# A change to a kernel

A Trainium2 kernel in raw Bass. Each change is traced through the code before it is run; then its result is given, and at the end why.

## The inputs

From the reference program:

~~~python
D_MODEL = 1024
BATCH = 1
SEQ = 256
DEPTH = 2
HEAD_DIM = 64
N_HEADS = D_MODEL // HEAD_DIM
N_HEADS_A = N_HEADS // 2
N_KV_A = N_HEADS_A // 4
N_HEADS_B = N_HEADS - N_HEADS_A
D_FF = 4 * D_MODEL
GRID_W = 64
AXIAL_THETA = 10000.0
ROPE_THETA = 500000.0
ROPE_DIM = HEAD_DIM // 4
BLOCK_Q = 128
DILATED_PATTERNS = ((128, 1), (512, 4), (2048, 16))
NORM_EPS = 1e-6
NEG_INF = -1e30
QA_W = N_HEADS_A * HEAD_DIM
KVA_W = N_KV_A * HEAD_DIM
QB_W = N_HEADS_B * HEAD_DIM
IN_W = QA_W + 2 * KVA_W + 3 * QB_W
MIX_W = QA_W + QB_W
D_FF_2 = 2816
D_MIX = D_MODEL
A_HEADS = 4
A_DIM = A_HEADS * HEAD_DIM
CHUNK = 128
B_GROUPS = 4
B_DIM = B_GROUPS * HEAD_DIM
B_CONV = 3
C_HEADS = 8
C_DIM = C_HEADS * HEAD_DIM
C_CONV = 4
RG_C = 8.0
IN_COLS = 2 * A_DIM + 3 * B_DIM + 2 * C_DIM
ALPHA = (2.0 * DEPTH) ** 0.25
BETA = (8.0 * DEPTH) ** -0.25
LN_EPS = 1e-5
_first_inputs = second_inputs
_narrow_inputs = second_inputs
_drawn_inputs = setup_inputs
def setup_inputs(seed=0):
    out = dict(first_inputs(seed))
    for name, value in second_inputs(seed + 1).items():
        if name != "x":
            out[name + "_2"] = value
    return out
def setup_inputs(seed=0):
    import zlib
    import numpy as np
    out = dict(_drawn_inputs(seed))
    spreads = {}
    factors = {'q_norm': 3.995, 'k_norm': 4.423, 'out_norm_a': 2.757, 'out_norm_b': 2.938}
    for name, (base, spread) in spreads.items():
        noise = np.random.default_rng([zlib.crc32(name.encode()), seed]).standard_normal(out[name].shape)
        drawn = base * np.exp(spread * noise) if base else spread * noise
        out[name] = __import__('jax').numpy.asarray(drawn.astype(out[name].dtype))
    for name, factor in factors.items():
        out[name] = (out[name] * factor).astype(out[name].dtype)
    return out
~~~

## The kernel

This version passes the check below. Parts that the changes do not touch are left out, as marked.

~~~python
import math
from contextlib import ExitStack
import concourse.bass as bass
import numpy as np
from concourse import mybir
P = 128
SEQ, D, DEPTH, HD = 256, 1024, 2, 64
T = SEQ // P
KD = D // P
FF1, FF2 = 4096, 2816
NHA, NKV, NHB = 8, 2, 8
GROUP = NHA // NKV
IN_W = 2304
QKA = (NHA + NKV) * HD
VA0 = QKA
QB0 = VA0 + NKV * HD
VB0 = QB0 + 2 * NHB * HD
SCALE = HD ** -0.5
RMS_EPS, LN_EPS = 1e-6, 1e-5
ALPHA = (2.0 * DEPTH) ** 0.25
AH, CONV_B, CONV_C, CT = 4, 3, 4, 4
RG_C = 8.0
RING, CW = 3, 2048
BLK = CW // KD
NI1, NI2 = FF1 // BLK, FF2 // BLK
WIN = IN_W // BLK
OUT1 = [2, 2, 2, 2]
OUT2 = [2, 1, 1, 1, 1, 2]
MLP0 = WIN + len(OUT1)
CH1 = MLP0 + 2 * NI1
FFN = 3 * NI2
CH2 = 2 * FFN + WIN + len(OUT2)
# ... lines 33 to 36 left out
ZORDER = [7, 8, 0, 1, 5, 6, 2, 3, 4]
# ... lines 38 to 40 left out
M_CONV, M_CB, M_BA, M_BI, M_LAM = 0, 16, 20, 24, 28
M_SC, M_SGB = 32, 38
NM = 42
MX0 = LN0 + DEPTH * N2
NCOL = MX0 + DEPTH * NM
WARM = 16
ORD1, ORD2, ORDP = 68, 101, 6
HEADS = [0, 4, 1, 5, 2, 6, 3, 7] + list(range(8, 16))
# ... lines 49 to 63 left out
ROWS = [
# ... lines 65 to 70 left out
NROWS = [DEPTH * C1, DEPTH * N2, DEPTH * NM + KD]
LAST_LN = LN0 - N2 + 2 * KD
def program(nc, ins, out):
    f32, f32r, i32 = mybir.dt.float32, mybir.dt.float32r, mybir.dt.int32
    bf16 = mybir.dt.bfloat16
    ALU, ACT, AX = mybir.AluOpType, mybir.ActivationFunctionType, mybir.AxisListType
    ds = bass.ds
    ctx = ExitStack()
    with ctx:
        def sb(name, shape, dt=f32):
            return ctx.enter_context(nc.sbuf_tensor(name, shape, dt))
        def sem(name):
            return ctx.enter_context(nc.semaphore(name))
# ... lines 84 to 133 left out
        sp = sb("sp", [P, 4, DEPTH * CT])
        def part(tensor, n, width):
            return tensor[:, :, :].rearrange("p a b -> p (a b)")[:, n * width:(n + 1) * width]
        W4 = CT * SEQ
# ... lines 138 to 160 left out
        def mixed(at, n=1):
            if at < 6:
                return [h[:, at * SEQ:(at + n) * SEQ] for h in (h_hi_flat, h_lo_flat)]
            return [a[:, at - 6:at - 6 + n, :].rearrange("p a b -> p (a b)") for a in (a_hi, a_lo)]
        acc = ctx.enter_context(nc.psum_tensor("acc", [P, 4, 512], f32))
        work = ctx.enter_context(nc.psum_tensor("work", [P, 4, 512], f32))
        def turned_bank(e):
            return (acc if e < 2 else work)[:, e % 2, :]
# ... lines 169 to 198 left out
        def turned_value(norm, bank):
            return norm * 8 + (3, 4, 7, 8)[bank]
        BASE2 = DEPTH * CH1
        def g1(l, c):
            return l * CH1 + c
        def g2(l, c):
            return l * CH2 + (BASE2 + c)
        def round1(l, c):
            return l * (CH1 // RING) + (c // RING + 1)
        def round2(l, c):
            return l * (CH2 // RING) + (BASE2 // RING + c // RING + 1)
        block = ctx.enter_context(nc.Block())
        @block.sync
        def _(sp_):
# ... lines 213 to 217 left out
            def slot_free(g):
                sp_.wait_ge(lo_done, g + 1)
                sp_.sem_inc(passed_sp, 1)
            def load(g, slot, src, k):
                slot_free(g)
                sp_.dma_start(raw[:, slot, :].rearrange("p (k n) -> p k n", k=k), src).then_inc(loaded[slot], 16)
            def wide(name, l, at):
                return ins[name][ds(l, 1), :, ds(at, BLK)].rearrange("o (k p) n -> p (o k) n", p=P)
            def tall(name, l, at, k):
                return ins[name][ds(l, 1), ds(at, k * P), :].rearrange("o (k p) n -> p (o k) n", p=P)
            with sp_.Fori(0, DEPTH) as l:
# ... lines 229 to 240 left out
                load(g1(l, CH1 - 1), (CH1 - 1) % RING, tall("w_mlp_out", l, (NI1 - 1) * BLK, 2), 2)
            def ffn(l, f, cb):
                m = l * 2 + f
                load(g2(l, cb), 0, wide("ffn_w_gate_2", m, 0), KD)
                load(g2(l, cb + 1), 1, wide("ffn_w_up_2", m, 0), KD)
                with sp_.Fori(0, NI2 - 1) as it:
                    i = it + 1
                    load(g2(l, cb + 2) + it * 3, 2, wide("ffn_w_gate_2", m, i * BLK), KD)
                    load(g2(l, cb + 3) + it * 3, 0, wide("ffn_w_up_2", m, i * BLK), KD)
                    load(g2(l, cb + 4) + it * 3, 1, tall("ffn_w_down_2", m, it * BLK, 2), 2)
                load(g2(l, cb + FFN - 1), 2, tall("ffn_w_down_2", m, (NI2 - 1) * BLK, 2), 2)
            with sp_.Fori(0, DEPTH) as l:
# ... lines 253 to 255 left out
                for j, k in enumerate(OUT2):
                    c = FFN + WIN + j
                    slot_free(g2(l, c))
                    sp_.dma_start(raw[:, c % RING, 0:k * D].rearrange("p (k n) -> p k n", k=k),
                                  tall("w_out_2", l, KORDER2[sum(OUT2[:j])] * P, k)).then_inc(loaded[c % RING], 16)
                ffn(l, 1, FFN + WIN + len(OUT2))
            for c in range(2):
# ... lines 263 to 272 left out
        def _(pool):
            n_order = [0]
            def link(ins_, base=0):
                n_order[0] += 1
                ins_.then_inc(pool_order, 1)
                pool.wait_ge(pool_order, base + n_order[0])
                pool.sem_inc(passed_pool, 1)
            def lo_part(g, slot):
                pool.wait_ge(hi_done, g + 1)
                pool.wait_ge(lo_done, g + 3)
                nc.gpsimd.tensor_tensor(w_lo[:, slot, :], raw[:, slot, :], w_hi[:, slot, :].bitcast(f32), ALU.subtract)\
                    .then_inc(lo_done, 1)
# ... lines 285 to 317 left out
            def lower(norm):
                for k in range(KD):
                    pool.wait_ge(aT_hi, norm * KD + (k + 1))
                    nc.gpsimd.tensor_tensor(a_lo[:, k, :], affine[k % 4], a_hi[:, k, :].bitcast(f32), ALU.subtract)\
                        .then_inc(aT_lo, 1)
            def affine_rows(norm, t, base, n_gb):
                pool.wait_ge(gb_loaded, n_gb)
                pool.wait_ge(xn_ready[t], (norm - 2 * DEPTH) * 2 + 2)
                link(nc.gpsimd.tensor_tensor(xn[:, t, :], xn[:, t, :], g_bc[:, :], ALU.mult), base)
                nc.gpsimd.tensor_tensor(xn[:, t, :], xn[:, t, :], b_bc[:, :], ALU.add).then_inc(x_affine, 1)
            def affine_and_scale(norm, base, n_gb):
                for t in range(T):
                    pool.wait_ge(xT, norm * 8 + (6 + 2 * t))
                    affine_rows(norm, t, base, n_gb)
                    pool.wait_ge(x_affine, (norm - 2 * DEPTH) * T + (t + 1))
                    pool.sem_inc(passed_pool, 1)
                    nc.gpsimd.tensor_scalar(x_tok[:, t, :], xn[:, t, :], ALPHA, None, ALU.mult).then_inc(x_scaled, 1)
            def load_gb(row):
                pool.dma_start(g_bc[:, :], ins["ln_g_2"][ds(row, 1), :].rearrange("o n -> (o n)").partition_broadcast(P))\
                    .then_inc(gb_loaded, 16)
                pool.dma_start(b_bc[:, :], ins["ln_b_2"][ds(row, 1), :].rearrange("o n -> (o n)").partition_broadcast(P))\
                    .then_inc(gb_loaded, 16)
# ... lines 340 to 342 left out
            with pool.Fori(0, DEPTH) as l:
# ... lines 344 to 360 left out
                nc.gpsimd.affine_select(out=sgu_rows[:, :, :], in_=sgu_rows[:, :, :], pattern=[[0, AH], [-1, P]],
                                        compare_op=ALU.is_ge, fill=0.0, base=0, channel_multiplier=1).then_inc(sgu_masked, 1)
                lower(norm0)
                affine_and_scale(norm0, base, gb + 32)
                load_gb(l * 3 + 1)
                for j in POOL2:
                    lo_part(l * CH2 + (BASE2 + FFN + j), j % RING)
                lower(norm0 + 1)
                affine_and_scale(norm0 + 1, base, gb + 64)
                load_gb(l * 3 + 2)
                assert n_order[0] - base0 == ORDP, n_order[0] - base0
            affine_rows(5 * DEPTH, 0, (DEPTH - 1) * ORDP, DEPTH * 96 + 16)
        @block.scalar
        def _(act):
            def width(c, outs, at):
                return outs[c - at] * D if at <= c < at + len(outs) else CW
            def split_hi(g, rnd, slot, w=CW):
                act.wait_ge(loaded[slot], rnd * 16)
                act.wait_ge(used, g + 1)
                nc.scalar.activation(w_hi[:, slot, 0:w], raw[:, slot, 0:w], ACT.Copy).then_inc(hi_done, 1)
            def split1(l, c, it=0):
                if c < CH1 + 2:
                    split_hi(g1(l, c) + it * 6, round1(l, c) + it * 2, c % RING)
            def split2(l, c, it=0):
                if c < CH2 + 2:
                    split_hi(g2(l, c) + it * 3, round2(l, c) + it, c % RING, width(c, OUT2, FFN + WIN))
            def sum_squares(norm):
                for t in range(T):
                    act.wait_ge(x_done, norm * 4 + (2 * t + 2))
                    nc.scalar.activation(xn[:, t, :], x_tok[:, t, :], ACT.Square,
                                         accum_out=ss[:, t:t + 1]).then_inc(sq_sum, 1)
            def turned_ln(norm):
                for k in range(KD):
                    act.wait_ge(affine_done, (norm - 2 * DEPTH) * KD + (k + 1))
                    nc.scalar.activation(a_hi[:, k, :], affine[k % 4], ACT.Copy).then_inc(aT_hi, 1)
            def normalise0(norm):
                act.wait_ge(tile0_sums, (norm - 2 * DEPTH) * 2)
                nc.scalar.activation(xn[:, 0, :], x_tok[:, 0, :], ACT.Identity, bias=0.0, scale=1.0,
                                     accum_out=shift[:, 2:3]).then_inc(tile0_stat, 1)
                act.wait_ge(mean_ready, norm - 2 * DEPTH)
                nc.scalar.activation(xn[:, 0, :], x_tok[:, 0, :], ACT.Square, bias=shift[:, 1:2],
                                     accum_out=shift[:, 3:4]).then_inc(tile0_stat, 1)
                act.wait_ge(shift_ready, norm - 2 * DEPTH)
                for n in range(2):
                    half = slice(n * 512, (n + 1) * 512)
                    nc.scalar.activation(xn[:, 0, half], x_tok[:, 0, half], ACT.Identity, bias=shift[:, 0:1], scale=rstd[:, 0:1])\
                        .then_inc(xn_ready[0], 1)
            def turned(norm, gain):
                for k in range(KD):
                    if k % 2 == 0:
                        act.wait_ge(xT, turned_value(norm, k // 2))
                    nc.scalar.activation(a_hi[:, k, :], work_flat[:, k * SEQ:(k + 1) * SEQ], ACT.Identity, bias=0.0,
                                         scale=cols[:, ds(gain + k, 1)]).then_inc(aT_hi, 1)
            def evac_proj(l, c):
                act.wait_ge(used, g1(l, c) + 4)
                if c == 0:
                    act.wait_ge(rstd_ready, l + 1)
                for t in range(T):
                    last = nc.scalar.activation(proj[:, t, c * BLK:(c + 1) * BLK], work[:, c % 2, t * BLK:(t + 1) * BLK],
                                                ACT.Identity, bias=0.0, scale=rstd[:, t:t + 1])
                last.then_inc(proj_ready, 1)
            def attend(l, e):
                act.wait_ge(nmax_ready, l * 16 + (e + 1))
                if e >= 2:
                    act.wait_ge(pT_ps, l * 16 + (e - 1))
                for t in range(T):
                    src = work[:, 2 + e % 2, t * SEQ:(t + 1) * SEQ] if e < NHA else masked[:, e % 2, t * SEQ:(t + 1) * SEQ]
                    last = nc.scalar.activation(prob[:, e % 2, t * SEQ:(t + 1) * SEQ], src, ACT.Exp,
                                                bias=nmax[:, HEADS[e], t:t + 1], scale=SCALE if e < NHA else 1.0,
                                                accum_out=rsum[:, HEADS[e], t:t + 1])
                last.then_inc(exp_done, 1)
            def evac_pT(l, e):
                act.wait_ge(pT_ps, l * 16 + (e + 1))
                if e >= 2:
                    act.wait_ge(pv_done, l * 16 + (e - 1))
                nc.scalar.activation(probT[:, e % 2, :], turned_bank(e), ACT.Copy).then_inc(pTB, 1)
            def y_squares(l, half):
                for t in range(T):
                    act.wait_ge(y_ready, l * 4 + (2 * half + t + 1))
                    nc.scalar.activation((sqs, rope_a)[half][:, t, 0:512], y_tok[:, t, half * 512:half * 512 + 512], ACT.Square,
                                         accum_out=ssy[:, 2 * half + t:2 * half + t + 1]).then_inc(y_sq, 1)
            def y_hi(l, k):
                act.wait_ge(yT_ps, l * 2 + (k // 4 + 1))
                nc.scalar.activation(a_hi[:, k, :], acc_flat[:, (4 + k % 4) * SEQ:(5 + k % 4) * SEQ], ACT.Identity, bias=0.0,
                                     scale=cols[:, ds(l * C1 + (2 * KD + k), 1)]).then_inc(yT_hi, 1)
# ... lines 446 to 448 left out
            with act.Fori(0, DEPTH) as l:
# ... lines 450 to 452 left out
                for kind, n in PLAN1:
                    if kind == "chunk":
                        evac_proj(l, n)
                    elif kind == "split":
                        split1(l, n)
                    elif kind == "ropeA":
                        act.wait_ge(proj_ready, l * WIN + 3)
# ... lines 460 to 469 left out
                    elif kind == "score":
                        if n >= NHA + 2:
                            evac_pT(l, n - 2)
                        attend(l, n)
                    elif kind == "turn" and n >= NHA + NHB - 2:
                        evac_pT(l, n)
                    elif kind == "yhi":
                        y_hi(l, n)
                split1(l, WIN + RING)
                y_squares(l, 0)
                y_squares(l, 1)
                split1(l, WIN + 1 + RING)
                split1(l, WIN + 2 + RING)
                sum_squares(l * 2 + 1)
                turned(l * 2 + 1, l * C1 + KD)
                split1(l, WIN + 3 + RING)
                def relu_u(l, i):
                    if not (isinstance(i, int) and i == 0):
                        act.wait_ge(h1_sq, l * NI1 + i)
                    nc.scalar.activation(relu[:, :], work[:, 0, :], ACT.Relu).then_inc(relu_done, 1)
                def hidden_hi(l, i, slot):
                    act.wait_ge(h1_sq, l * NI1 + i + 1)
                    nc.scalar.activation(h_hi[:, slot, :], hid[:, :], ACT.Copy).then_inc(h1_hi, 1)
                act.wait_ge(used, g1(l, MLP0) + 4)
                relu_u(l, 0)
                split1(l, MLP0 + 3)
                hidden_hi(l, 0, 0)
                def mlp_body(it, guard):
                    for j in range(3):
                        i, c = it * 3 + (1 + j), MLP0 + 1 + 2 * j
                        last = c + 6 * guard
                        act.wait_ge(used, g1(l, c) + it * 6 + 4)
                        relu_u(l, i)
                        split1(l, c + 3, it)
                        hidden_hi(l, i, (1 + j) % 3)
                        if last + 4 < CH1 + 2:
                            split1(l, c + 4, it)
                with act.Fori(0, (NI1 - 1) // 3 - 1) as it:
                    mlp_body(it, 0)
                mlp_body((NI1 - 1) // 3 - 1, (NI1 - 1) // 3 - 1)
            sum_squares(2 * DEPTH)
            act.wait_ge(lam_abs, 1)
            nc.scalar.activation(sp[:, 1, :], sp[:, 0, :], ACT.Exp, scale=-1.0).then_inc(lam_exp, 1)
            def ffn(l, f, cb):
                def silu(i):
                    if not (isinstance(i, int) and i == 0):
                        act.wait_ge(h2_f, (l * 2 + f) * NI2 + i)
                    nc.scalar.activation(relu[:, :], work[:, 0, :], ACT.Silu).then_inc(silu_done, 1)
                def hidden_hi(i, slot):
                    act.wait_ge(h2_f, (l * 2 + f) * NI2 + i + 1)
                    nc.scalar.activation(h_hi[:, slot, :], hid[:, :], ACT.Copy).then_inc(h2_hi, 1)
                act.wait_ge(used, g2(l, cb) + 4)
                silu(0)
                split2(l, cb + 3)
                split2(l, cb + 4)
                hidden_hi(0, 0)
                def body(it, last):
                    i, c = it + 1, cb + 2
                    act.wait_ge(used, g2(l, c) + it * 3 + 4)
                    silu(i)
                    for n in (3, 4, 5):
                        if n == 5:
                            if not last:
                                act.wait_ge(used, g2(l, c) + it * 3 + 6)
                            hidden_hi(i, int(last))
                        if not last or c + 3 * (NI2 - 2) + n < cb + FFN + 2:
                            split2(l, c + n, it)
                with act.Fori(0, NI2 - 2) as it:
                    body(it, False)
                body(NI2 - 2, True)
            with act.Fori(0, DEPTH) as l:
                norm0 = l * 3 + (2 * DEPTH + 1)
                mx = l * NM + MX0
                turned_ln(norm0 - 1)
                split2(l, 2)
                ffn(l, 0, 0)
                normalise0(norm0)
                turned_ln(norm0)
                split2(l, FFN + 2)
                for j in range(WIN):
                    c = FFN + j
# ... lines 551 to 565 left out
                    elif j < 8:
                        nc.scalar.activation((bg, cgt)[j - 6], bank, ACT.Copy).then_inc(z_done, 1)
                    split2(l, c + RING)
                    if j == 2:
                        for n in range(2):
# ... lines 571 to 602 left out
        def _(dve):
            order = {"n": 0, "base": 0}
            def step(ins_):
                order["n"] += 1
                ins_.then_inc(dve_order, 1)
                return order["n"]
            def after(n):
                dve.wait_ge(dve_order, order["base"] + n)
            def link(ins_):
                after(step(ins_))
            def width(c, outs, at):
                return outs[c - at] * D if at <= c < at + len(outs) else CW
            def split_lo(g, slot, w=CW):
                dve.wait_ge(hi_done, g + 1)
                nc.vector.tensor_tensor(w_lo[:, slot, 0:w], raw[:, slot, 0:w], w_hi[:, slot, 0:w].bitcast(f32), ALU.subtract)\
                    .then_inc(lo_done, 1)
            def split1(l, c, it=0):
                split_lo(g1(l, c) + it * 6, c % RING)
            def split2(l, c, it=0):
                split_lo(g2(l, c) + it * 3, c % RING, width(c, OUT2, FFN + WIN))
            def rsqrt(dst, src, n, scale, eps):
                v, y, h, b = (nwt[:, r, 0:n] for r in range(4))
                link(nc.vector.tensor_scalar(v, src, scale, eps, ALU.mult, ALU.add))
                nc.vector.tensor_scalar(y.bitcast(i32), v.bitcast(i32), -0.5, float(0x5f3759df), ALU.mult, ALU.add)
                link(nc.vector.tensor_scalar(h, v, -0.5, None, ALU.mult))
                for turn in range(3):
                    link(nc.vector.tensor_tensor(b, y, y, ALU.mult))
                    link(nc.vector.tensor_tensor(b, b, h, ALU.mult))
                    last = nc.vector.scalar_tensor_tensor(dst if turn == 2 else y, b, 1.5, y, ALU.add, ALU.mult)
                    if turn < 2:
                        link(last)
                return last
            def turned(norm, gain):
                for k in range(KD):
                    dve.wait_ge(aT_hi, norm * KD + (k // 2 * 2 + 2))
                    nc.vector.scalar_tensor_tensor(a_lo[:, k, :], work_flat[:, k * SEQ:(k + 1) * SEQ], cols[:, ds(gain + k, 1)],
                                                   a_hi[:, k, :].bitcast(f32), ALU.mult, ALU.subtract).then_inc(aT_lo, 1)
            def turned_ln(norm, gain, bias):
                for k in range(KD):
                    if k % 2 == 0:
                        dve.wait_ge(xT, turned_value(norm, k // 2))
                    if k >= 4:
                        dve.wait_ge(aT_lo, norm * KD + (k - 3))
                    nc.vector.tensor_scalar(affine[k % 4], work_flat[:, k * SEQ:(k + 1) * SEQ], cols[:, ds(gain + k, 1)],
                                            cols[:, ds(bias + k, 1)], ALU.mult, ALU.add).then_inc(affine_done, 1)
            def quarter_ready(norm, g, q):
                if q < 3:
                    dve.wait_ge(sums, (norm - 1) * 3 + (q + 1))
                else:
                    dve.wait_ge(used, g + 4)
            def residual(norm, g, factor):
                for q in range(4):
                    t, n = q // 2, q % 2
                    x = x_tok[:, t, n * 512:(n + 1) * 512]
                    quarter_ready(norm, g, q)
                    nc.vector.scalar_tensor_tensor(x, acc[:, q, :], factor[:, t:t + 1], x, ALU.mult, ALU.add).then_inc(x_done, 1)
# ... lines 659 to 717 left out
            nc.vector.tensor_copy(cols[:, LN0:NCOL], tabs[:, DEPTH * C1:DEPTH * C1 + NCOL - LN0]).then_inc(cols_ready, 1)
            dve.wait_ge(cols_ready, 3)
            at = DEPTH * C1 + NCOL - LN0
            nc.vector.tensor_copy(cols[:, LAST_LN:LAST_LN + KD], tabs[:, at:at + KD]).then_inc(cols_ready, 1)
            lam = cols[:, MX0:MX0 + DEPTH * NM].rearrange("p (l m) -> p l m", m=NM)[:, :, M_LAM:M_LAM + CT]
            sv = [sp[:, n, :].rearrange("p (l m) -> p l m", m=CT) for n in range(4)]
            dve.wait_ge(x_loaded, 16 * T)
            dve.sem_inc(x_done, 4)
            split1(0, 0)
            setup = 0
            def rope_global(l):
                for t in range(T):
                    dve.wait_ge(qk_sq, l * T + (t + 1))
                    link(nc.vector.tensor_reduce(ssA[:, t * 10:(t + 1) * 10], sqs[:, t, :].rearrange("p (h d) -> p h d", d=HD),
                                                 AX.X, ALU.add))
                link(rsqrt(rstdA[:, :], ssA[:, :], 20, 1.0 / HD, RMS_EPS))
                dve.wait_ge(rope_tab, l * 20 + 20)
                for t in range(T):
                    m = rope_b[:, t, :].rearrange("p (h d) -> p h d", d=HD)
                    link(nc.vector.tensor_tensor(m, proj[:, t, 0:QKA].rearrange("p (h d) -> p h d", d=HD),
                                                 rstdA[:, t * 10:(t + 1) * 10].unsqueeze(2).broadcast_to((P, NHA + NKV, HD)), ALU.mult))
                    nc.vector.tensor_tensor(rope_a[:, t, :], rope_b[:, t, :], cg[:, t, :], ALU.mult)
                    halves = [x[:, t, :].rearrange("p (a b c) -> p a b c", b=2, c=16) for x in (rope_b, sg, sqs)]
                    for b in range(2):
                        link(nc.vector.tensor_tensor(halves[2][:, :, b, :], halves[0][:, :, 1 - b, :], halves[1][:, :, b, :], ALU.mult))
                    for g in range(NKV):
                        q = slice(g * GROUP * HD, (g + 1) * GROUP * HD)
                        nc.vector.tensor_tensor(
                            qkA[:, t, 0:NHA * HD].rearrange("p (i g d) -> p g i d", g=NKV, d=HD)[:, g, :, :],
                            rope_a[:, t, q].rearrange("p (i d) -> p i d", d=HD),
                            sqs[:, t, q].rearrange("p (i d) -> p i d", d=HD), ALU.add)
                    nc.vector.tensor_tensor(qkA[:, t, NHA * HD:], rope_a[:, t, NHA * HD:], sqs[:, t, NHA * HD:], ALU.add)\
                        .then_inc(ropeA_done, 1)
# ... lines 751 to 764 left out
            def row_max(l, e):
                dve.wait_ge(s_ready, l * 16 + (e + 1))
                h = HEADS[e]
                scores = work[:, 2 + e % 2, :]
                if e < NHA:
                    link(nc.vector.tensor_reduce(rinv[:, h, :], scores.rearrange("p (t s) -> p t s", t=T), AX.X, ALU.max))
                    nc.vector.tensor_scalar(nmax[:, h, :], rinv[:, h, :], -SCALE, None, ALU.mult).then_inc(nmax_ready, 1)
                else:
                    dve.wait_ge(exp_done, l * 16 + (e - 1))
                    link(nc.vector.scalar_tensor_tensor(masked[:, e % 2, :], scores, SCALE, logc_flat, ALU.mult, ALU.add))
                    nc.vector.tensor_reduce(nmax[:, h, :], masked[:, e % 2, :].rearrange("p (t s) -> p t s", t=T),
                                            AX.X, ALU.max, negate=True).then_inc(nmax_ready, 1)
            logc_flat = logc[:, :, :].rearrange("p t s -> p (t s)")
            def evac_pT(l, e):
                dve.wait_ge(pT_ps, l * 16 + (e + 1))
                if e >= 2:
                    dve.wait_ge(pv_done, l * 16 + (e - 1))
                nc.vector.tensor_copy(probT[:, e % 2, :], turned_bank(e)).then_inc(pTA, 1)
            def y_scale(l, n):
                half, t = n // 2, n % 2
                hs_ = slice(8 * half, 8 * half + 8)
                if t == 0:
                    dve.wait_ge(pv_done, l * 16 + (8 * half + 8))
                    link(nc.vector.reciprocal(rinv[:, hs_, :], rsum[:, hs_, :]))
                y = y_tok[:, t, half * 512:half * 512 + 512].rearrange("p (h d) -> p h d", d=HD)
                o = acc[:, (2, 0)[half] + t, :].rearrange("p (h d) -> p h d", d=HD)
                nc.vector.tensor_tensor(y, o, rinv[:, hs_, t].unsqueeze(2).broadcast_to((P, 8, HD)), ALU.mult).then_inc(y_ready, 1)
            def y_lo(l, k):
                dve.wait_ge(yT_hi, l * 8 + (k // 2 * 2 + 2))
                nc.vector.scalar_tensor_tensor(a_lo[:, k, :], acc_flat[:, (4 + k % 4) * SEQ:(5 + k % 4) * SEQ],
                                               cols[:, ds(l * C1 + (2 * KD + k), 1)],
                                               a_hi[:, k, :].bitcast(f32), ALU.mult, ALU.subtract).then_inc(yT_lo, 1)
            with dve.Fori(0, DEPTH) as l:
                order["n"], order["base"] = 0, l * ORD1 + setup
                turned(l * 2, l * C1)
                split1(l, 1)
                dve.wait_ge(sq_sum, l * 2 * T + T)
                rsqrt(rstd[:, :], ss[:, 0:T], T, 1.0 / D, RMS_EPS).then_inc(rstd_ready, 1)
                split1(l, 2)
                for kind, n in PLAN1:
                    if kind == "split" and n not in POOL1:
                        split1(l, n)
                    elif kind == "ropeA":
                        rope_global(l)
# ... lines 809 to 813 left out
                    elif kind == "score":
                        row_max(l, n)
                    elif kind == "turn" and n < NHA:
                        evac_pT(l, n)
                    elif kind == "yscale":
                        y_scale(l, n)
                    elif kind == "ylo":
                        y_lo(l, n)
                dve.wait_ge(lo_done, g1(l, WIN + RING) + 3)
                split1(l, WIN + RING)
                dve.wait_ge(y_sq, l * 4 + 4)
                link(rsqrt(rstdy[:, :], ssy[:, :], 4, 1.0 / 512, RMS_EPS))
                split1(l, WIN + 1 + RING)
                dve.wait_ge(used, g1(l, WIN + 1) + 4)
                for t in range(T):
                    for n in range(2):
                        x = x_tok[:, t, n * 512:(n + 1) * 512]
                        link(nc.vector.scalar_tensor_tensor(x, work[:, 2 * t + n, :], rstdy[:, t:t + 1], x, ALU.mult, ALU.add))
                residual(l * 2 + 1, g1(l, MLP0 - 1), rstdy[:, T:])
                turned(l * 2 + 1, l * C1 + KD)
                split1(l, WIN + 2 + RING)
                dve.wait_ge(sq_sum, (l * 2 + 2) * T)
                link(nc.vector.tensor_scalar(rms2[:, 0, :], ss[:, 0:T], 1.0 / D, RMS_EPS, ALU.mult, ALU.add))
                link(nc.vector.reciprocal(rms2[:, 1, :], rms2[:, 0, :]))
                split1(l, WIN + 3 + RING)
                def square(l, i):
                    dve.wait_ge(relu_done, l * NI1 + i + 1)
                    if not (isinstance(i, int) and i == 0):
                        dve.wait_ge(h1_lo, l * NI1 + i)
                    nc.vector.tensor_tensor(hid[:, :], relu[:, :], relu[:, :], ALU.mult).then_inc(h1_sq, 1)
                def hidden_lo(l, i, slot):
                    dve.wait_ge(h1_hi, l * NI1 + i + 1)
                    nc.vector.tensor_tensor(h_lo[:, slot, :], hid[:, :], h_hi[:, slot, :].bitcast(f32), ALU.subtract).then_inc(h1_lo, 1)
                square(l, 0)
                split1(l, MLP0 + 3)
                hidden_lo(l, 0, 0)
                def mlp_body(it, guard):
                    for j in range(3):
                        i, c = it * 3 + (1 + j), MLP0 + 1 + 2 * j
                        last = c + 6 * guard
                        square(l, i)
                        split1(l, c + 3, it)
                        hidden_lo(l, i, (1 + j) % 3)
                        if last + 4 < CH1 + 1:
                            split1(l, c + 4, it)
                with dve.Fori(0, (NI1 - 1) // 3 - 1) as it:
                    mlp_body(it, 0)
                mlp_body((NI1 - 1) // 3 - 1, (NI1 - 1) // 3 - 1)
                residual(l * 2 + 2, g1(l, CH1 - 1), rms2[:, 1, :])
                assert order["n"] == ORD1, order["n"]
            order["n"], order["base"] = 0, setup + DEPTH * ORD1
            nc.vector.memset(xrp, 0.0).then_inc(conv_pads, 1)
            nc.vector.memset(cxp, 0.0).then_inc(conv_pads, 1)
            dve.wait_ge(sq_sum, (2 * DEPTH + 1) * T)
            link(rsqrt(rstd[:, :], ss[:, 0:T], T, 1.0 / D, RMS_EPS))
            for t in range(T):
                for n in range(2):
                    half = slice(n * 512, (n + 1) * 512)
                    nc.vector.tensor_scalar(xn[:, t, half], x_tok[:, t, half], rstd[:, t:t + 1], None, ALU.mult)\
                        .then_inc(xn_ready[t], 1)
# ... lines 874 to 877 left out
            link(nc.vector.tensor_tensor(sp[:, 1, :], sp[:, 1, :], sp[:, 2, :], ALU.mult))
            link(nc.vector.tensor_tensor(sp[:, 0, :], sp[:, 1, :], sp[:, 1, :], ALU.mult))
            link(nc.vector.tensor_scalar(sp[:, 2, :], sp[:, 0, :], 1.0 / 17, None, ALU.mult))
            for odd in (15, 13, 11, 9, 7, 5, 3):
                link(nc.vector.scalar_tensor_tensor(sp[:, 2, :], sp[:, 2, :], 1.0 / odd, sp[:, 0, :], ALU.add, ALU.mult))
            link(nc.vector.scalar_tensor_tensor(sp[:, 2, :], sp[:, 2, :], 1.0, sp[:, 1, :], ALU.add, ALU.mult))
            link(nc.vector.tensor_scalar(sp[:, 2, :], sp[:, 2, :], RG_C, None, ALU.mult))
            link(nc.vector.tensor_scalar(sv[0], lam, -RG_C / 2, 0.0, ALU.mult, ALU.max))
            nc.vector.tensor_tensor(sp[:, 3, :], sp[:, 0, :], sp[:, 2, :], ALU.add).then_inc(sp_ready, 1)
            before2 = setup + DEPTH * ORD1 + order["n"]
            def ffn(l, f, cb):
                def hidden(i):
                    dve.wait_ge(silu_done, (l * 2 + f) * NI2 + i + 1)
                    if not (isinstance(i, int) and i == 0):
                        dve.wait_ge(h2_lo, (l * 2 + f) * NI2 + i)
                    nc.vector.tensor_tensor(hid[:, :], relu[:, :], work[:, 1, :], ALU.mult).then_inc(h2_f, 1)
                def hidden_lo(i, slot):
                    dve.wait_ge(h2_hi, (l * 2 + f) * NI2 + i + 1)
                    nc.vector.tensor_tensor(h_lo[:, slot, :], hid[:, :], h_hi[:, slot, :].bitcast(f32), ALU.subtract).then_inc(h2_lo, 1)
                split2(l, cb + 3)
                dve.wait_ge(used, g2(l, cb + 1) + 4)
                hidden(0)
                split2(l, cb + 4)
                hidden_lo(0, 0)
                def body(it, last):
                    i, c = it + 1, cb + 2
                    for n in (3, 4, 5):
                        if n == 4:
                            dve.wait_ge(used, g2(l, c) + it * 3 + 5)
                            hidden(i)
                        if n == 5:
                            hidden_lo(i, int(last))
                        if not last or c + 3 * (NI2 - 2) + n < cb + FFN + 1:
                            split2(l, c + n, it)
                with dve.Fori(0, NI2 - 2) as it:
                    body(it, False)
                body(NI2 - 2, True)
            with dve.Fori(0, DEPTH) as l:
                order["n"], order["base"] = 0, l * ORD2 + before2
                norm0 = l * 3 + (2 * DEPTH + 1)
                gains = l * N2 + LN0
                mx = l * NM + MX0
                turned_ln(norm0 - 1, l * N2 + LAST_LN, l * N2 + (LAST_LN + 3 * KD))
                split2(l, 1)
                split2(l, 2)
                ffn(l, 0, 0)
                layer_norm(norm0, g2(l, FFN - 1), 0.5)
                turned_ln(norm0, gains, gains + 3 * KD)
                split2(l, FFN + 1)
                split2(l, FFN + 2)
                def causal_conv(j):
                    dve.wait_ge(tap0_done, l * CT + (2 * j + 2))
# ... lines 930 to 940 left out
                causal_conv(0)
                split2(l, FFN + 3)
                causal_conv(1)
                split2(l, FFN + 4)
# ... lines 945 to 1032 left out
        def _(pe):
            def chunk_ready(g):
                pe.wait_ge(lo_done, g + 4)
            def weights(slot, k, at, n):
                return [w[:, slot, k + at:k + at + n] for w in (w_hi, w_lo)]
            def product(dst, left, right, start, stop=False):
                (lh, ll), (rh, rl) = left, right
                nc.tensor.matmul(dst, lh, rh, start=start, stop=False, skip_group_check=True)
                nc.tensor.matmul(dst, lh, rl, start=False, stop=False, skip_group_check=True)
                return nc.tensor.matmul(dst, ll, rh, start=False, stop=stop, skip_group_check=True)
            def turn_norm(src, ready):
                for half in range(2):
                    for t in range(T):
                        pe.wait_ge(*ready(t, half))
                        for k in range(4 * half, 4 * half + 4):
                            at = k * SEQ + t * P
                            last = nc.tensor.transpose(work_flat[:, at:at + P], src[:, t, k * P:(k + 1) * P], ident[:, :])
                            if k % 2 == 1:
                                last.then_inc(xT, 1)
            def keep_clock():
                for _ in range(WARM):
                    nc.tensor.matmul(work[:, 3, :], zero[:, 0:P], zero[:, :], start=True, stop=True)
            def by_tokens(g, slot, bank, norm=None):
                chunk_ready(g)
                for k in range(KD):
                    if norm is not None and k % 2 == 0:
                        pe.wait_ge(aT_lo, norm * KD + (k + 2))
                    for t in range(T):
                        tok = slice(t * P, (t + 1) * P)
                        last = product(work[:, bank, t * BLK:(t + 1) * BLK], (a_hi[:, k, tok], a_lo[:, k, tok]),
                                       weights(slot, k * BLK, 0, BLK), start=(k == 0 and t == 0), stop=(k == KD - 1))
                last.then_inc(used, 1)
            def by_features(g, slot, bank, norm=None, layer_norm=False):
                chunk_ready(g)
                for k in range(KD):
# ... lines 1068 to 1077 left out
                last.then_inc(used, 1)
            def down(g, slot, left, nk, dst=acc, start=False, stop=False, quarters=False):
                chunk_ready(g)
                def part_of(k, t, n):
                    hi, lo = left(k)
                    tok = slice(t * P, (t + 1) * P)
                    return product(dst[:, 2 * t + n, :], (hi[:, tok], lo[:, tok]), weights(slot, k * D, n * 512, 512),
                                   start=start and k == 0, stop=stop and k == nk - 1)
                if quarters:
                    for t in range(T):
                        for n in range(2):
                            for k in range(nk):
                                last = part_of(k, t, n)
                            last.then_inc(used if t == T - 1 and n == 1 else sums, 1)
                else:
                    for k in range(nk):
# ... lines 1094 to 1097 left out
            def open_sums():
                for b in range(4):
                    nc.tensor.matmul(acc[:, b, 0:2], zero[:, 0:P], zero[:, 0:2], start=True, stop=False, skip_group_check=True)
# ... lines 1101 to 1151 left out
            def out(l, j):
                k0, nk, group = sum(OUT1[:j]), OUT1[j], j // 2
                pe.wait_ge(yT_lo, l * 8 + 4 * (group + 1))
                down(g1(l, WIN + j), (WIN + j) % RING, lambda k: (a_hi[:, k0 + k, :], a_lo[:, k0 + k, :]), nk,
                     (work, acc)[group], start=(j % 2 == 0), stop=(j % 2 == 1), quarters=(j == len(OUT1) - 1))
# ... lines 1157 to 1165 left out
            with pe.Fori(0, DEPTH) as l:
# ... lines 1167 to 1206 left out
                turn_norm(x_tok, lambda t, half: (x_done, l * 8 + (2 * t + half + 5)))
                def hidden(slot):
                    return lambda k: (h_hi[:, slot, k * SEQ:(k + 1) * SEQ], h_lo[:, slot, k * SEQ:(k + 1) * SEQ])
                by_features(g1(l, MLP0), MLP0 % RING, 0, l * 2 + 1)
                open_sums()
                with pe.Fori(0, (NI1 - 1) // 3) as it:
                    for j in range(3):
                        i, c = it * 3 + (1 + j), MLP0 + 1 + 2 * j
                        pe.wait_ge(relu_done, l * NI1 + i)
                        by_features(g1(l, c) + it * 6, c % RING, 0)
                        pe.wait_ge(h1_lo, l * NI1 + i)
                        down(g1(l, c + 1) + it * 6, (c + 1) % RING, hidden(j % 3), 2)
                pe.wait_ge(h1_lo, l * NI1 + NI1)
                down(g1(l, CH1 - 1), (CH1 - 1) % RING, hidden((NI1 - 1) % 3), 2, stop=True, quarters=True)
            def ffn(l, f, cb, norm):
                def hidden(slot):
                    return lambda k: (h_hi[:, slot, k * SEQ:(k + 1) * SEQ], h_lo[:, slot, k * SEQ:(k + 1) * SEQ])
                m = (l * 2 + f) * NI2
                by_features(g2(l, cb), 0, 0, norm, layer_norm=True)
                by_features(g2(l, cb + 1), 1, 1)
                open_sums()
                with pe.Fori(0, NI2 - 1) as it:
                    pe.wait_ge(silu_done, m + it + 1)
                    by_features(g2(l, cb + 2) + it * 3, 2, 0)
                    pe.wait_ge(h2_f, m + it + 1)
                    by_features(g2(l, cb + 3) + it * 3, 0, 1)
                    pe.wait_ge(h2_lo, m + it + 1)
                    down(g2(l, cb + 4) + it * 3, 1, hidden(0), 2)
                pe.wait_ge(h2_lo, m + NI2)
                down(g2(l, cb + FFN - 1), 2, hidden(1), 2, stop=True, quarters=True)
            with pe.Fori(0, DEPTH) as l:
# ... lines 1238 to 1292 left out
    def rotation(p, half, theta):
        freqs = np.float32(theta) ** (-np.arange(half, dtype=np.float32) / np.float32(half))
        ang = p.astype(np.float32)[:, None] * freqs.astype(np.float32)[None, :]
        cos, sin = np.cos(ang.astype(np.float64)), np.sin(ang.astype(np.float64))
        return np.concatenate([cos, cos], -1), np.concatenate([-sin, sin], -1)
    def tiled(a):
        return np.ascontiguousarray(a.reshape(T, P, -1).transpose(1, 0, 2).astype(np.float32))
# ... lines 1300 to 1306 left out
_INS = {
# ... lines 1308 to 1312 left out
def kernel(**inputs):
# ... lines 1314 to 1323 left out
    for name, a in arrays.items():
        ins[name] = nc.dram_tensor(name, a.shape, mybir.dt.from_np(a.dtype), kind="ExternalInput").ap()
    out = nc.dram_tensor("y", (SEQ, D), mybir.dt.float32, kind="ExternalOutput").ap()
# ... lines 1327 to 1330 left out
~~~

## The check

Each version is built for the chip and then run in the instruction-level simulator with its race detector on. The run must end, and the outputs must be finite and agree with the reference within bounds. A version can fail by a data race, a semaphore race, a deadlock, NaN or inf, wrong values, a read of memory that it has not written, or a refusal by the build. The simulator fills memory that was never written with NaN and refuses most reads of bytes that still belong to an earlier tile.

## Change 1, to the kernel above

~~~diff
--- before.py
+++ after.py
@@ -379,11 +379,9 @@
                 act.wait_ge(used, g + 1)
                 nc.scalar.activation(w_hi[:, slot, 0:w], raw[:, slot, 0:w], ACT.Copy).then_inc(hi_done, 1)
             def split1(l, c, it=0):
-                if c < CH1 + 2:
-                    split_hi(g1(l, c) + it * 6, round1(l, c) + it * 2, c % RING)
+                split_hi(g1(l, c) + it * 6, round1(l, c) + it * 2, c % RING)
             def split2(l, c, it=0):
-                if c < CH2 + 2:
-                    split_hi(g2(l, c) + it * 3, round2(l, c) + it, c % RING, width(c, OUT2, FFN + WIN))
+                split_hi(g2(l, c) + it * 3, round2(l, c) + it, c % RING, width(c, OUT2, FFN + WIN))
             def sum_squares(norm):
                 for t in range(T):
                     act.wait_ge(x_done, norm * 4 + (2 * t + 2))
@@ -483,43 +481,42 @@
                 sum_squares(l * 2 + 1)
                 turned(l * 2 + 1, l * C1 + KD)
                 split1(l, WIN + 3 + RING)
-                def relu_u(l, i):
-                    if not (isinstance(i, int) and i == 0):
+                def relu_u(l, i, first=False):
+                    if not first:
                         act.wait_ge(h1_sq, l * NI1 + i)
                     nc.scalar.activation(relu[:, :], work[:, 0, :], ACT.Relu).then_inc(relu_done, 1)
                 def hidden_hi(l, i, slot):
                     act.wait_ge(h1_sq, l * NI1 + i + 1)
                     nc.scalar.activation(h_hi[:, slot, :], hid[:, :], ACT.Copy).then_inc(h1_hi, 1)
                 act.wait_ge(used, g1(l, MLP0) + 4)
-                relu_u(l, 0)
+                relu_u(l, 0, first=True)
                 split1(l, MLP0 + 3)
                 hidden_hi(l, 0, 0)
-                def mlp_body(it, guard):
+                def mlp_round(it, last=False):
                     for j in range(3):
                         i, c = it * 3 + (1 + j), MLP0 + 1 + 2 * j
-                        last = c + 6 * guard
                         act.wait_ge(used, g1(l, c) + it * 6 + 4)
                         relu_u(l, i)
                         split1(l, c + 3, it)
                         hidden_hi(l, i, (1 + j) % 3)
-                        if last + 4 < CH1 + 2:
+                        if not (last and j == 2):
                             split1(l, c + 4, it)
                 with act.Fori(0, (NI1 - 1) // 3 - 1) as it:
-                    mlp_body(it, 0)
-                mlp_body((NI1 - 1) // 3 - 1, (NI1 - 1) // 3 - 1)
+                    mlp_round(it)
+                mlp_round((NI1 - 1) // 3 - 1, last=True)
             sum_squares(2 * DEPTH)
             act.wait_ge(lam_abs, 1)
             nc.scalar.activation(sp[:, 1, :], sp[:, 0, :], ACT.Exp, scale=-1.0).then_inc(lam_exp, 1)
             def ffn(l, f, cb):
-                def silu(i):
-                    if not (isinstance(i, int) and i == 0):
+                def silu(i, first=False):
+                    if not first:
                         act.wait_ge(h2_f, (l * 2 + f) * NI2 + i)
                     nc.scalar.activation(relu[:, :], work[:, 0, :], ACT.Silu).then_inc(silu_done, 1)
                 def hidden_hi(i, slot):
                     act.wait_ge(h2_f, (l * 2 + f) * NI2 + i + 1)
                     nc.scalar.activation(h_hi[:, slot, :], hid[:, :], ACT.Copy).then_inc(h2_hi, 1)
                 act.wait_ge(used, g2(l, cb) + 4)
-                silu(0)
+                silu(0, first=True)
                 split2(l, cb + 3)
                 split2(l, cb + 4)
                 hidden_hi(0, 0)
@@ -532,8 +529,7 @@
                             if not last:
                                 act.wait_ge(used, g2(l, c) + it * 3 + 6)
                             hidden_hi(i, int(last))
-                        if not last or c + 3 * (NI2 - 2) + n < cb + FFN + 2:
-                            split2(l, c + n, it)
+                        split2(l, c + n, it)
                 with act.Fori(0, NI2 - 2) as it:
                     body(it, False)
                 body(NI2 - 2, True)
@@ -724,7 +720,6 @@
             dve.wait_ge(x_loaded, 16 * T)
             dve.sem_inc(x_done, 4)
             split1(0, 0)
-            setup = 0
             def rope_global(l):
                 for t in range(T):
                     dve.wait_ge(qk_sq, l * T + (t + 1))
@@ -795,7 +790,7 @@
                                                cols[:, ds(l * C1 + (2 * KD + k), 1)],
                                                a_hi[:, k, :].bitcast(f32), ALU.mult, ALU.subtract).then_inc(yT_lo, 1)
             with dve.Fori(0, DEPTH) as l:
-                order["n"], order["base"] = 0, l * ORD1 + setup
+                order["n"], order["base"] = 0, l * ORD1
                 turned(l * 2, l * C1)
                 split1(l, 1)
                 dve.wait_ge(sq_sum, l * 2 * T + T)
@@ -836,32 +831,31 @@
                 link(nc.vector.tensor_scalar(rms2[:, 0, :], ss[:, 0:T], 1.0 / D, RMS_EPS, ALU.mult, ALU.add))
                 link(nc.vector.reciprocal(rms2[:, 1, :], rms2[:, 0, :]))
                 split1(l, WIN + 3 + RING)
-                def square(l, i):
+                def square(l, i, first=False):
                     dve.wait_ge(relu_done, l * NI1 + i + 1)
-                    if not (isinstance(i, int) and i == 0):
+                    if not first:
                         dve.wait_ge(h1_lo, l * NI1 + i)
                     nc.vector.tensor_tensor(hid[:, :], relu[:, :], relu[:, :], ALU.mult).then_inc(h1_sq, 1)
                 def hidden_lo(l, i, slot):
                     dve.wait_ge(h1_hi, l * NI1 + i + 1)
                     nc.vector.tensor_tensor(h_lo[:, slot, :], hid[:, :], h_hi[:, slot, :].bitcast(f32), ALU.subtract).then_inc(h1_lo, 1)
-                square(l, 0)
+                square(l, 0, first=True)
                 split1(l, MLP0 + 3)
                 hidden_lo(l, 0, 0)
-                def mlp_body(it, guard):
+                def mlp_round(it, last=False):
                     for j in range(3):
                         i, c = it * 3 + (1 + j), MLP0 + 1 + 2 * j
-                        last = c + 6 * guard
                         square(l, i)
                         split1(l, c + 3, it)
                         hidden_lo(l, i, (1 + j) % 3)
-                        if last + 4 < CH1 + 1:
+                        if not (last and j == 2):
                             split1(l, c + 4, it)
                 with dve.Fori(0, (NI1 - 1) // 3 - 1) as it:
-                    mlp_body(it, 0)
-                mlp_body((NI1 - 1) // 3 - 1, (NI1 - 1) // 3 - 1)
+                    mlp_round(it)
+                mlp_round((NI1 - 1) // 3 - 1, last=True)
                 residual(l * 2 + 2, g1(l, CH1 - 1), rms2[:, 1, :])
                 assert order["n"] == ORD1, order["n"]
-            order["n"], order["base"] = 0, setup + DEPTH * ORD1
+            order["n"], order["base"] = 0, DEPTH * ORD1
             nc.vector.memset(xrp, 0.0).then_inc(conv_pads, 1)
             nc.vector.memset(cxp, 0.0).then_inc(conv_pads, 1)
             dve.wait_ge(sq_sum, (2 * DEPTH + 1) * T)
@@ -884,11 +878,11 @@
             link(nc.vector.tensor_scalar(sp[:, 2, :], sp[:, 2, :], RG_C, None, ALU.mult))
             link(nc.vector.tensor_scalar(sv[0], lam, -RG_C / 2, 0.0, ALU.mult, ALU.max))
             nc.vector.tensor_tensor(sp[:, 3, :], sp[:, 0, :], sp[:, 2, :], ALU.add).then_inc(sp_ready, 1)
-            before2 = setup + DEPTH * ORD1 + order["n"]
+            before2 = DEPTH * ORD1 + order["n"]
             def ffn(l, f, cb):
-                def hidden(i):
+                def hidden(i, first=False):
                     dve.wait_ge(silu_done, (l * 2 + f) * NI2 + i + 1)
-                    if not (isinstance(i, int) and i == 0):
+                    if not first:
                         dve.wait_ge(h2_lo, (l * 2 + f) * NI2 + i)
                     nc.vector.tensor_tensor(hid[:, :], relu[:, :], work[:, 1, :], ALU.mult).then_inc(h2_f, 1)
                 def hidden_lo(i, slot):
@@ -896,7 +890,7 @@
                     nc.vector.tensor_tensor(h_lo[:, slot, :], hid[:, :], h_hi[:, slot, :].bitcast(f32), ALU.subtract).then_inc(h2_lo, 1)
                 split2(l, cb + 3)
                 dve.wait_ge(used, g2(l, cb + 1) + 4)
-                hidden(0)
+                hidden(0, first=True)
                 split2(l, cb + 4)
                 hidden_lo(0, 0)
                 def body(it, last):
@@ -907,7 +901,7 @@
                             hidden(i)
                         if n == 5:
                             hidden_lo(i, int(last))
-                        if not last or c + 3 * (NI2 - 2) + n < cb + FFN + 1:
+                        if not last or n < 5:
                             split2(l, c + n, it)
                 with dve.Fori(0, NI2 - 2) as it:
                     body(it, False)
~~~

### Trace

1. Hunks in order.
 - ScalarE `split1`/`split2`: the guards `c < CH1 + 2` and `c < CH2 + 2` go. They touch `raw`, `w_hi`, `loaded`, `used`, `hi_done`.
 - ScalarE `relu_u`: the test for i == 0 becomes `first`. Semaphore `h1_sq`, buffer `relu`.
 - ScalarE `mlp_body` becomes `mlp_round`; `last + 4 < CH1 + 2` becomes `not (last and j == 2)`. It decides one `split1`.
 - ScalarE `silu`: same `first` form. The guard before `split2(l, c + n, it)` goes.
 - VectorE: `setup = 0` and its uses go from the `dve_order` bases.
 - VectorE `square`, `hidden`: `first` form. `h1_lo`, `h2_lo`.
 - VectorE `mlp_body` becomes `mlp_round`; `last + 4 < CH1 + 1` becomes `not (last and j == 2)`.
 - VectorE `ffn` body: the guard becomes `not last or n < 5`.

2. Constants. BLK = 2048 / 8 = 256, NI1 = 16, NI2 = 11, WIN = 9, MLP0 = 9 + 4 = 13, CH1 = 13 + 32 = 45, FFN = 33, CH2 = 66 + 9 + 6 = 81. The chunks of a first-phase layer are 0..44, so c = 45 and 46 are chunks 0 and 1 of the next layer.

3. Does dropping the guard inside `split1` add a split? The printed calls pass at most c + 4 = 22 in the MLP, and WIN + 3 + RING = 15 before it. All are below 47, so nothing printed changes. In `split2` the literal c is at most 48 + 2 + 5 = 55 in `ffn(l, 1, ...)`, below 83. The projection loop reaches 33 + 8 + 3 = 44. The calls after the projection are partly left out, and no excess can be shown there.

4. `first` flags. The old exemption held only for the integer 0. In the MLP the unrolled call has it = 4 and i = 13..15; in the loop i is a runtime value. `relu_u(l, 0, first=True)`, `silu(0, first=True)`, `square(l, 0, first=True)` and `hidden(0, first=True)` cover the same four calls. No wait is gained or lost.

5. `setup` was 0, so `l * ORD1`, `DEPTH * ORD1` and `before2` keep their values.

6. ScalarE ffn guard: the old test in the last body is cb + 2 + 27 + n < cb + 35, so n < 6, true for 3, 4, 5. Dropping it is neutral. VectorE: cb + 29 + n < cb + 34, so n < 5. The new text says the same.

7. VectorE MLP guard: the old `last` at it = 4 is 14 + 24 = 38, then 40 and 42. `last + 4` is 42, 44, 46 against 46: true, true, false. `not (last and j == 2)` gives the same three answers. VectorE leaves chunk 46 to `split1(l, 1)` at the next layer's start.

8. ScalarE MLP guard: the same 42, 44, 46 stand against CH1 + 2 = 47: true, true, true. The new condition gives true, true, false. So ScalarE no longer makes `w_hi` of c = 46, chunk 1 of the next layer. Is it made elsewhere? The opening of the ScalarE layer loop is left out, but the diff does not touch it, and in the version before, c = 46 was already split here. The count `hi_done >= g + 1` is met exactly when each chunk is split once, so no second split of chunk 1 can be there inside the loop.

9. Counts over layer 0. Formerly 0..46 gave `hi_done` = 47. Now 0..45 gives 46. In layer 1 VectorE runs `split1(l, 1)`: g = 46, `dve.wait_ge(hi_done, 47)`. The next ScalarE split is chunk 2, g = 47, slot 2, which waits `loaded[2]` at round1(1, 2) = 16, value 256, and `used` at 48, chunk 44 used. Those are reachable. It raises `hi_done` to 47 and releases VectorE.

10. What VectorE then reads: `raw[:, 1, :]` and `w_hi[:, 1, :]`, since 46 % 3 = 1. `raw` slot 1 was filled by the DMA of chunk 46, whose completion goes to `loaded[1]`. Formerly ScalarE waited `loaded[1]` before its increment, and that ordered the DMA before VectorE. Now the releasing increment has waited only `loaded[2]`. Can the later DMA on the same SP queue stand in? The Trainium skill's page "DMA: Bandwidth & Descriptors" says that completion is not FIFO per issuing engine and that only the full semaphore count shows that the data landed. So VectorE's read of `raw` slot 1 is behind no wait for that DMA's own count: likely a data race.

11. The values are wrong too. `w_hi` slot 1 still holds chunk 43's high part, and `weights(slot, ...)` gives PE that stale part for projection chunk 1 of layer 1. That access is ordered but wrong.

12. Does the shortage also block? In layer 1 ScalarE splits c = 2..45, 44 increments, so `hi_done` ends at 46 + 44 = 90. VectorE's `split1(l, c + 3, it)` for c = 45 has g = 90 and waits 91. ScalarE goes on to `hidden_hi`, then `sum_squares(2 * DEPTH)`, which waits `x_done` from the VectorE `residual` behind that split. Neither moves: a deadlock at the end of layer 1, if the run gets that far.

13. Middle of layer 1: each VectorE split now needs ScalarE one chunk ahead. At c = 15, `hi_done` comes from chunk 16, whose `used` wait is chunk 13, and PE needs only lo 13 and `aT_lo`. That moves, so no earlier stop appears in the printed lines. PLAN1 is left out, so the order inside it is not claimed.

14. Ranking. The likely unordered read of `raw` slot 1 at the start of layer 1 comes first on every schedule. The stale high part follows, and the deadlock comes at the end of layer 1. With the race detector on, the forecast is a data race; a deadlock is the alternative if the detector treats one queue's DMAs as ordered.

Verdict before the run: it fails with a data race (chance of passing: 2 in 100).

### Result

The version deadlocked.

~~~text
DeadlockException: Deadlock detected!
simulate(): machine quiescent with 13 timeline(s) still parked — deadlock:
  Core 0: DVE waits for ACT, ACT waits for DVE.
  The program has branches, so an instruction said to be still to come may never run.
  Core 0: DVE is stuck at I-3260 (TensorTensor, kernel.py:613): hi_done (Sem103) is 90 and must be >= 91. ACT I-1775 (Activation, kernel.py:380) would add 1, but comes 24 instructions after I-1717, where ACT is stuck; 32 more instructions would add to it.
  Core 0: ACT is stuck at I-1717 (Activation, kernel.py:388): x_done (Sem126) is 16 and must be >= 18. DVE I-3028 (TensorScalarPtr, kernel.py:654) adds 1 on each pass of its loop, and DVE is stuck in that loop at I-3260; 7 more instructions would add to it.
  Core 0: PL is stuck at I-720 (TensorTensor, kernel.py:321): aT_hi (Sem
~~~

## Trying a fix

Steps 8 and 12 found this fault: `hi_done` is 90 against VectorE's 91, and `x_done` is 16 against the 18 of `sum_squares(2 * DEPTH)`. ScalarE's `not (last and j == 2)` set it off. ScalarE must split c = 46 again; VectorE's guard is right.

~~~diff
--- before.py
+++ after.py
@@ -500,6 +500,5 @@
                         split1(l, c + 3, it)
                         hidden_hi(l, i, (1 + j) % 3)
-                        if not (last and j == 2):
-                            split1(l, c + 4, it)
+                        split1(l, c + 4, it)
                 with act.Fori(0, (NI1 - 1) // 3 - 1) as it:
                     mlp_round(it)
~~~

ScalarE again splits c = 46 in each layer, after waiting on `loaded[1]`, so layer 0 ends with `hi_done` at 47 and layer 1 at 92, as in the passing version. That closes the deadlock and the stale high part. The remaining risk is a left-out call that relied on a dropped guard in `split1` or `split2`; every printed call stays within the old bounds, so a pass is likely. Chance of passing: 95 in 100.

The patched version passed the check.

The run confirms that the deadlock is gone and that no race or wrong value is left for the check to find; the patched version was not run on a chip. The patch cures the fault and adds no order beyond that of the passing version. It gives up only the new ScalarE guard, and leaves `last` in ScalarE's `mlp_round` without effect. The other hunks passed together and were not tested one by one.

## Why change 1 failed

The deciding rule is in the code: VectorE's `split_lo` waits for `hi_done` to reach g + 1, and in the printed lines only ScalarE's `split_hi` raises it. Before the change, ScalarE's own bound, `CH1 + 2`, kept it one chunk further ahead than VectorE's `CH1 + 1`. The cycle is in the program's own waits, so a chip would hang too (not run there).

The trace in hindsight. The cause was found: step 8 finds the lost split and step 12 the deadlock. Step 14 went wrong by ranking the read of `raw` slot 1 first and assuming that the checker would report it.

The message names no race. The checker may order two loads issued on one SP queue; the message does not say. Step 12 is a deadlock certain by count, whereas step 10 is only a possible order, and step 14 names the deadlock as its own alternative.

Step 11 overstates: VectorE computes `w_lo` as `raw` minus that same stale `w_hi`, so the two parts still sum to chunk 46 up to rounding. What suffers is precision: the omitted low-by-low term is no longer a product of two small parts; the size of that error was not measured.

The patched version does not have the stale high part: its ScalarE splits chunk 46 after waiting for `loaded[1]` to reach 256.

To carry over. When a guard on a producer's look-ahead is rewritten to match the consumer's, evaluate both old bounds at the last trip (here 47 and 46), then total the increments to the end of the last layer against the largest wait. A shortage that certainly blocks decides the result only if no earlier race is reported, here one that depends on whether the checker orders one queue's DMAs.
